# A change to a kernel

A Trainium2 kernel in Tile for eight cores. Each change is traced through the code before it is run; then its result is given, and at the end why.

## The inputs

From the reference program:

~~~python
D_MODEL = 1024
BATCH = 1
SEQ = 512
DEPTH = 2
CHUNK = 64
EPS = 1e-6
NEG_INF = -1e30
ATTN_HEADS = 8
ATTN_KV_HEADS = 2
ATTN_GROUP = ATTN_HEADS // ATTN_KV_HEADS
ATTN_HEAD_DIM = 64
ATTN_WIDTH = ATTN_HEADS * ATTN_HEAD_DIM
ATTN_KV_WIDTH = ATTN_KV_HEADS * ATTN_HEAD_DIM
WINDOW = 128
WINDOW_CHUNKS = WINDOW // CHUNK
BAND = WINDOW_CHUNKS * CHUNK
NUM_BUCKETS = 32
MAX_DISTANCE = 128
POOL_WIDTH = D_MODEL // 2
POOL_WINDOWS = (2, 4, 8, 16)
POOL_GROUPS = len(POOL_WINDOWS)
POOL_GROUP_DIM = POOL_WIDTH // POOL_GROUPS
SSM_WIDTH = D_MODEL
SSM_HEAD_DIM = 64
SSM_HEADS = SSM_WIDTH // SSM_HEAD_DIM
SSM_GROUPS = 4
SSM_HEADS_PER_GROUP = SSM_HEADS // SSM_GROUPS
SSM_STATE = 128
SSM_CONV = 4
SSM_CHUNK = CHUNK
SSM_CONV_DIM = SSM_WIDTH + 2 * SSM_GROUPS * SSM_STATE
N_BRANCHES = 3
IN_WIDTH = sum(IN_SPLITS)
kernel_name = "hybrid_gated_streaming_block"
_drawn_inputs = setup_float32
def setup_float32(seed: int = 0) -> dict:
    key = jax.random.key(0)
    ks = jax.random.split(key, 24)
    f32 = jnp.float32
    def nrm(k, shape, sc):
        return jax.random.normal(k, shape, f32) * sc
    dt0 = jnp.exp(jax.random.uniform(ks[12], (DEPTH, SSM_HEADS), f32, float(np.log(1e-3)), float(np.log(1e-1))))
    return {
        'x': nrm(ks[0], (BATCH, SEQ, D_MODEL), 1.0),
        'c': nrm(ks[1], (BATCH, D_MODEL), 1.0),
        'w_ada': nrm(ks[2], (DEPTH, D_MODEL, 3 * D_MODEL), 0.5 * D_MODEL ** -0.5),
        'b_ada': nrm(ks[3], (DEPTH, 3 * D_MODEL), 0.02),
        'norm_w': 1.0 + nrm(ks[4], (DEPTH, D_MODEL), 0.02),
        'w_in': nrm(ks[5], (DEPTH, D_MODEL, IN_WIDTH), D_MODEL ** -0.5),
        'rel_bias': nrm(ks[6], (NUM_BUCKETS, ATTN_HEADS), 0.5),
        'attn_sinks': nrm(ks[7], (DEPTH, ATTN_HEADS), 1.0),
        'pool_w': nrm(ks[8], (DEPTH, POOL_GROUPS, POOL_GROUP_DIM, POOL_GROUP_DIM), POOL_GROUP_DIM ** -0.5),
        'pool_scale': 1.0 + nrm(ks[9], (DEPTH, POOL_WIDTH), 0.1),
        'conv_w': nrm(ks[10], (DEPTH, SSM_CONV, SSM_CONV_DIM), SSM_CONV ** -0.5),
        'conv_b': nrm(ks[11], (DEPTH, SSM_CONV_DIM), 0.02),
        'dt_bias': dt0 + jnp.log(-jnp.expm1(-dt0)),
        'a_log': jnp.log(jax.random.uniform(ks[13], (DEPTH, SSM_HEADS), f32, 1.0, 16.0)),
        'd_skip': 1.0 + nrm(ks[14], (DEPTH, SSM_HEADS), 0.1),
        'ssm_norm_w': 1.0 + nrm(ks[15], (DEPTH, SSM_WIDTH), 0.02),
        'w_pa': nrm(ks[16], (DEPTH, ATTN_WIDTH, D_MODEL), ATTN_WIDTH ** -0.5),
        'w_pb': nrm(ks[17], (DEPTH, POOL_WIDTH, D_MODEL), POOL_WIDTH ** -0.5),
        'w_pc': nrm(ks[18], (DEPTH, SSM_WIDTH, D_MODEL), SSM_WIDTH ** -0.5),
        'w_out': nrm(ks[19], (DEPTH, D_MODEL, D_MODEL), D_MODEL ** -0.5),
        'final_norm_w': 1.0 + nrm(ks[20], (D_MODEL,), 0.02),
    }
def setup_float32(seed=0):
    import zlib
    import numpy as np
    out = dict(_drawn_inputs(seed))
    spreads = {}
    factors = {'norm_w': 6.944,
     'rel_bias': 4.758,
     'attn_sinks': 8.0,
     'pool_scale': 4.02,
     'conv_b': 64.0,
     'd_skip': 200.0,
     'ssm_norm_w': 192.149,
     'final_norm_w': 27.304,
     'a_log': 2.864}
    for name, (base, spread) in spreads.items():
        noise = np.random.default_rng([zlib.crc32(name.encode()), seed]).standard_normal(out[name].shape)
        drawn = base * np.exp(spread * noise) if base else spread * noise
        out[name] = __import__('jax').numpy.asarray(drawn.astype(out[name].dtype))
    for name, factor in factors.items():
        out[name] = (out[name] * factor).astype(out[name].dtype)
    return out
def setup_inputs():
    return {k: jnp.asarray(v).astype(jnp.bfloat16) for k, v in setup_float32(0).items()}
~~~

## The kernel

This version passes the check below.

~~~python
import numpy as np
import ml_dtypes
from concourse import bass, mybir
AF = mybir.ActivationFunctionType
OP = mybir.AluOpType
AX = mybir.AxisListType
BF = mybir.dt.bfloat16
F32 = mybir.dt.float32
EIGHT = ("core_a", "core_b", "hbm")
ALL = [list(range(8))]
EPS = 1e-6
def input_shard_spec():
    return {
        "x": (None, EIGHT, None),
        "w_ada": (None, None, EIGHT),
        "b_ada": (None, EIGHT),
        "rel_bias": (None, EIGHT),
        "attn_sinks": (None, EIGHT),
        "dt_bias": (None, EIGHT),
        "a_log": (None, EIGHT),
        "d_skip": (None, EIGHT),
    }
def _consts():
    i = np.arange(128)
    ident = np.eye(128)
    tri = (i[:, None] <= i[None, :]).astype(np.float64)
    upper = (i[:, None] > i[None, :]).astype(np.float64)
    neg = np.where(i[:, None] > i[None, :], -1e30, 0.0)
    ones = np.ones((128, 128))
    return np.concatenate([ident, tri, upper, neg, ones], axis=1).astype(ml_dtypes.bfloat16)
def _pool_tables():
    out = np.zeros((4, 128, 3, 128))
    s = np.arange(128)[:, None]
    t = np.arange(128)[None, :]
    for g, w in enumerate((2, 4, 8, 16)):
        band = ((s <= t) & (s > t - w)).astype(np.float64)
        eye = (s == t).astype(np.float64)
        out[g, :, 0] = band / np.minimum(t + 1, w) - eye
        out[g, :, 1] = band / w - eye
        out[g, :, 2] = ((s - 128) > t - w).astype(np.float64) / w
    return out.astype(ml_dtypes.bfloat16)
def _bucket_onehot():
    rel = np.arange(256) - 127
    half, max_exact = 16, 8
    ret = (rel > 0).astype(np.int32) * half
    n = np.abs(rel)
    large = max_exact + (np.log(np.maximum(n, 1) / max_exact) / np.log(128 / max_exact) * (half - max_exact)).astype(np.int32)
    large = np.minimum(large, half - 1)
    b = ret + np.where(n < max_exact, n, large)
    return (np.arange(32)[:, None] == b[None, :]).astype(ml_dtypes.bfloat16)
def kernel(tc, ins, outs):
    nc = tc.nc
    from contextlib import ExitStack
    ET = mybir.EngineType
    with ExitStack() as st:
        sb = st.enter_context(tc.sbuf_pool(name="sb", bufs=1))
        wk = st.enter_context(tc.sbuf_pool(name="wk", bufs=1))
        pp = st.enter_context(tc.psum_pool(name="pp", bufs=1))
        st.enter_context(tc.manual_schedule(engines={ET.PE, ET.Activation, ET.DVE, ET.Pool, ET.SP}))
        _body(tc, nc, ins, outs, sb, wk, pp)
def _body(tc, nc, ins, outs, sb, wk, pp):
    V, S, G, T = nc.vector, nc.scalar, nc.gpsimd, nc.tensor
    SYNC = mybir.DependencyInfo(mybir.DependencyClass.Sync, mybir.DependencyReason.DATA)
    def bc3(ap, n, t=64):
        return ap.unsqueeze(2).to_broadcast([ap.shape[0], n, t])
    c_d = nc.inline_tensor(_consts(), name="k_consts")
    pool_d = nc.inline_tensor(_pool_tables(), name="k_pool")
    oh_d = nc.inline_tensor(_bucket_onehot(), name="k_onehot")
    f_d = nc.dram_tensor("k_fscratch", [64, 256], BF)
    ccol = sb.tile([128, 8], BF, name="ccol")
    bcol = sb.tile([128, 2, 3], BF, name="bcol")
    x_rows = sb.tile([64, 1024], BF, name="x_rows")
    cst = sb.tile([128, 640], BF, name="cst")
    ada = [sb.tile([128, 8, 384], BF, name=f"ada{l}") for l in range(2)]
    rows = sb.tile([128, 128], BF, name="rows")
    rows2 = sb.tile([32, 128], BF, name="rows2")
    bc_bf = sb.tile([128, 16], BF, name="bc_bf")
    ptab = sb.tile([128, 3, 128], BF, name="ptab")
    oh = sb.tile([32, 256], BF, name="oh")
    rb = sb.tile([32, 1], BF, name="rb")
    def row_bcast(t, off, n, npart):
        return bass.AP(tensor=t, offset=off, ap=[[0, npart], [1, n]])
    def ada_src(l, h):
        return ins["w_ada"][l].rearrange("(k p) c -> p k c", p=128)[:, 4 * h:4 * h + 4, :]
    nc.sync.dma_start(out=ada[0][:, 0:4], in_=ada_src(0, 0))
    nc.sync.dma_start(out=ada[0][:, 4:8], in_=ada_src(0, 1))
    nc.sync.dma_start(out=x_rows[:], in_=ins["x"][0])
    pid = nc.sync.partition_id()
    pg = nc.gpsimd.partition_id()
    pg2 = nc.gpsimd.snap(pg // 2)
    pid2 = nc.sync.snap(pid // 2)
    pid4 = nc.sync.snap(pid // 4)
    S.dma_start(out=ccol[:], in_=ins["c"][0].rearrange("(r f) -> f r", f=128))
    S.dma_start(out=cst[:], in_=c_d[:, :])
    S.dma_start(out=bcol[:], in_=ins["b_ada"].rearrange("l (r f) -> f l r", f=128))
    junk = sb.tile([128, 512], BF, name="junk")
    V.memset(junk[:], 0.0)
    V.memset(rows[:], 0.0)
    V.memset(rows2[:], 0.0)
    V.memset(bc_bf[:], 0.0)
    Ve = sb.tile([128, 4, 64], BF, name="Ve")
    V.memset(Ve[64:128, 0, :], 0.0)
    eps = sb.tile([128, 1], F32, name="eps")
    V.memset(eps[:], EPS)
    S.preload_act_table_set("silu_and_others")
    G.dma_start(out=rows[14:30, :], in_=ins["norm_w"].rearrange("l (r f) -> (l r) f", f=128))
    G.dma_start(out=rows[30:46, :], in_=ins["ssm_norm_w"].rearrange("l (r f) -> (l r) f", f=128))
    G.dma_start(out=rows[46:54, :], in_=ins["final_norm_w"].rearrange("(r f) -> r f", f=128))
    for rep in range(2):
        G.dma_start(out=rows[84:100, 64 * rep:64 * rep + 64], in_=ins["pool_scale"].rearrange("l (r f) -> (l r) f", f=64))
    ident = cst[:, 0:128]
    tri = cst[:, 128:256]
    upper = cst[:, 256:384]
    ones = cst[:, 512:640]
    w_in = ins["w_in"]
    W = []
    pieces = []
    def piece(dst, src):
        pieces.append((dst, src))
    for l in range(2):
        wv = w_in[l].rearrange("(k p) c -> p k c", p=128)
        w = {}
        for nm, n in (("A", 258), ("x", 128), ("BC", 256), ("z", 128), ("gg", 128), ("gl", 384)):
            w[nm] = sb.tile([128, 8, n], BF, name=f"w{nm}{l}")
        w["pool"] = sb.tile([128, 8, 128], BF, name=f"wpool{l}")
        for nm in ("ab", "c", "o"):
            w[nm] = sb.tile([128, 8, 1024], BF, name=f"w{nm}", tag=f"w{nm}")
        W.append(w)
        piece(w["A"][:, :, 192:256], wv[:, :, bass.ds(1280 + pid * 64, 64)])
        piece(w["A"][:, :, 64:192], (wv, 512 + pid4 * 64, 128, 64))
        piece(w["A"][:, :, 256:258], wv[:, :, bass.ds(5376 + pid * 2, 2)])
        piece(w["A"][:, :, 0:64], wv[:, :, bass.ds(pid * 64, 64)])
        piece(w["x"][:], wv[:, :, bass.ds(3328 + pid * 128, 128)])
        piece(w["BC"][:, :, 0:128], wv[:, :, bass.ds(4352 + pid2 * 128, 128)])
        piece(w["BC"][:, :, 128:256], wv[:, :, bass.ds(4864 + pid2 * 128, 128)])
        piece(w["gg"][:], (wv, 768 + pid * 64, 1024, 64))
        piece(w["z"][:], wv[:, :, bass.ds(2304 + pid * 128, 128)])
        for h in range(2):
            piece(w["gl"][:, 4 * h:4 * h + 4], wv[:, 4 * h:4 * h + 4, bass.ds(5392 + pid * 384, 384)])
        piece(w["pool"][64:128], ins["pool_w"][l].rearrange("g (h c) d -> c (g h) d", h=2))
        for p0, nm in ((64, "w_pb"), (0, "w_pa")):
            sv = ins[nm][l].rearrange("(r p) n -> p r n", p=64)
            for h in range(2):
                piece(w["ab"][p0:p0 + 64, 4 * h:4 * h + 4], sv[:, 4 * h:4 * h + 4])
        for nm, src in (("c", "w_pc"), ("o", "w_out")):
            sv = ins[src][l].rearrange("(r p) n -> p r n", p=128)
            for h in range(4):
                piece(w[nm][:, 2 * h:2 * h + 2], sv[:, 2 * h:2 * h + 2])
        if l == 0:
            for h in range(2):
                piece(ada[1][:, 4 * h:4 * h + 4], ada_src(1, h))
    fed = [0]
    def feed(n, after=None):
        for _ in range(n):
            if fed[0] >= len(pieces):
                return
            dst, src = pieces[fed[0]]
            fed[0] += 1
            if isinstance(src, tuple):
                wv, off, step, n_ = src
                src = wv[:, :, bass.ds(off, step + n_)].rearrange("p k c -> p k c")
                a = src[:, :, 0:n_]
                b = src[:, :, step:step + n_]
                half = dst.shape[2] // 2
                for d_, s_ in ((dst[:, :, 0:half], a), (dst[:, :, half:], b)):
                    i = nc.sync.dma_start(out=d_, in_=s_)
                    if after is not None:
                        tc.add_manual_dep(i.ins, after.ins.name, SYNC, reason="meter")
                continue
            i = nc.sync.dma_start(out=dst, in_=src)
            if after is not None:
                tc.add_manual_dep(i.ins, after.ins.name, SYNC, reason="meter")
    feed(2)
    XC = ((0, 4), (4, 6), (6, 8))
    HC = ((0, 2), (2, 4), (4, 8))
    r_mod = [sb.tile([128, 8, 3], F32, name=f"r_mod{l}") for l in range(2)]
    r_h = [[sb.tile([128, 8, b - a, 64], BF, name=f"r_h{l}{i}") for i, (a, b) in enumerate(HC)] for l in range(2)]
    r_ab = [sb.tile([128, 8, 128], BF, name=f"r_ab{l}") for l in range(2)]
    r_y = [sb.tile([128, 8, 64], BF, name=f"r_y{l}") for l in range(2)]
    r_g = [sb.tile([128, 8, 192], BF, name=f"r_g{l}") for l in range(2)]
    r_o = sb.tile([128, 8, 512], BF, name="r_o")
    shared = [t[:] for t in r_mod + r_h[0] + r_h[1] + r_ab + r_y + r_g + [r_o]]
    with tc.collective(replica_groups=ALL, shared_outs=shared, sems=18) as cc:
        sem_i = [0]
        def exch(dst, src, **kw):
            sem = cc.sems[sem_i[0]]
            sem_i[0] += 1
            cc.remote_dma_broadcast_einops(dst, src, remote_sem=sem, **kw)
            cc.wait_inc(sem, 16, acquire=[dst])
        def gather(dst, src):
            f = "f" if len(src.shape) == 2 else "f g"
            exch(dst, src, repeat=f"R p {f} -> S p R {f}")
        def alltoall(dst, src):
            exch(dst, src, rearrange="R P S F -> S P R F")
        def bank(i, shape=(128, 512), dt=F32):
            return pp.tile(list(shape), dt, name=f"b{i}", tag=f"b{i}", bufs=1)
        def warm(n):
            p = bank(7)
            for _ in range(n):
                T.matmul(p[:], lhsT=junk[:, 0:128], rhs=junk[:], start=True, stop=True)
        warm(8)
        cf = sb.tile([128, 8], F32, name="cf")
        S.activation(cf[:], ccol[:], AF.Silu)
        S.preload_act_table_set("natural_log_exp_and_others")
        cact = sb.tile([128, 8, 2], BF, name="cact")
        V.tensor_copy(cact[:, :, 0], cf[:])
        V.tensor_tensor(out=cact[:, :, 1], in0=cf[:], in1=cact[:, :, 0], op=OP.subtract)
        S.dma_start(out=rb[:], in_=ins["rel_bias"][:, :])
        S.dma_start(out=oh[:], in_=oh_d[:, :])
        mods = {}
        pcol = sb.tile([128, 128], F32, name="pcol")
        def modulation(l):
            mp = bank(3, (128, 3, 2))
            for j in range(3):
                for k in range(8):
                    T.matmul(mp[:, j, :], lhsT=ada[l][:, k, 128 * j:128 * j + 128], rhs=cact[:, k, :],
                             start=(k == 0), stop=(k == 7))
            ms = wk.tile([128, 3], F32, name=f"ms{l}")
            V.tensor_tensor(out=ms[:], in0=mp[:, :, 0], in1=bcol[:, l, :], op=OP.add)
            i = V.tensor_tensor(out=ms[:], in0=mp[:, :, 1], in1=ms[:], op=OP.add)
            gather(r_mod[l][:], ms[:])
            return i
        def mod_finish(l):
            mt = r_mod[l][:].rearrange("p r j -> p (r j)")
            A = sb.tile([128, 8], F32, name=f"A{l}")
            V.scalar_tensor_tensor(out=A[:], in0=mt[:, 8:16], scalar=1.0, in1=pcol[:, 14 + 8 * l:22 + 8 * l],
                                   op0=OP.add, op1=OP.mult)
            gt = sb.tile([128, 8], F32, name=f"gt{l}")
            V.tensor_scalar(out=gt[:], in0=mt[:, 16:24], scalar1=0.5, scalar2=None, op0=OP.mult)
            mods[l] = (A, mt[:, 0:8], gt)
        xT = sb.tile([128, 8, 64], F32, name="xT")
        def rstd_of(sq, idx, n):
            rp = bank(1, (128, n, 64))
            for g in range(n):
                for i, k in enumerate(idx[g]):
                    T.matmul(rp[:, g, :], lhsT=ones, rhs=sq[:, k, :], start=(i == 0), stop=(i == len(idx[g]) - 1))
            return rp
        def rstd_fin(rp, n, cnt):
            lt = wk.tile([128, n, 64], F32, name=f"lt{n}")
            S.activation(lt[:], rp[:], AF.Ln, scale=1.0 / cnt, bias=eps[:, 0:1])
            rs = wk.tile([128, n, 64], F32, name=f"rs{n}")
            S.activation(rs[:], lt[:], AF.Exp, scale=-0.5)
            return rs
        def x_stat():
            sq = wk.tile([128, 8, 64], BF, name="sq")
            for a, b in XC:
                S.activation(sq[:, a:b], xT[:, a:b], AF.Square)
            return rstd_of(sq, [range(8)], 1)
        i_mod0 = modulation(0)
        feed(2, i_mod0)
        xt_ps = bank(5, (128, 8, 64), BF)
        for k in range(8):
            T.transpose(xt_ps[:, k, :], x_rows[:, 128 * k:128 * k + 128], ident[0:64, 0:64])
        V.tensor_copy(xT[:], xt_ps[:])
        pcol_ps = bank(4, (128, 128), BF)
        T.transpose(pcol_ps[:], rows[:], ident)
        V.tensor_copy(pcol[:], pcol_ps[:])
        rp0 = x_stat()
        rs0 = rstd_fin(rp0, 1, 1024)
        feed(1, i_mod0)
        offs = (pg * 128, 1024 + pg2 * 128, 1536 + pg2 * 128)
        for gi in range(3):
            G.dma_start(out=rows2[8 * gi:8 * gi + 8, :],
                        in_=ins["conv_w"].rearrange("l t c -> (l t) c")[:, bass.ds(offs[gi], 128)])
            G.dma_start(out=rows2[24 + 2 * gi:26 + 2 * gi, :], in_=ins["conv_b"][:, bass.ds(offs[gi], 128)])
        S.dma_start(out=bc_bf[:, 0:2], in_=row_bcast(ins["attn_sinks"], 0, 2, 128))
        S.dma_start(out=bc_bf[:, 2:6], in_=row_bcast(ins["dt_bias"], 0, 4, 128))
        S.dma_start(out=bc_bf[:, 6:10], in_=row_bcast(ins["a_log"], 0, 4, 128))
        S.dma_start(out=bc_bf[:, 10:14], in_=row_bcast(ins["d_skip"], 0, 4, 128))
        F_ps = bank(3, (64, 256))
        T.matmul(F_ps[:], lhsT=rb[:, 0:1].to_broadcast([32, 64]), rhs=oh[:], start=True, stop=True)
        F_sb = sb.tile([64, 256], BF, name="F_sb")
        S.copy(F_sb[:], F_ps[:])
        S.dma_start(out=f_d[:, :], in_=F_sb[:])
        bias = sb.tile([128, 4, 128], BF, name="bias")
        def toep(off, n):
            return bass.AP(tensor=f_d, offset=off, ap=[[255, 64], [1, n]])
        b1 = sb.tile([128, 128], BF, name="b1")
        warm(7)
        mod_finish(0)
        def norm_xa(A):
            xa = wk.tile([128, 8, 64], F32, name="xa")
            V.tensor_tensor(out=xa[:], in0=xT[:], in1=bc3(A, 8), op=OP.mult)
            return xa
        def emit_h(l, xa, shift, rs):
            for i, (a, b) in enumerate(HC):
                hs = wk.tile([128, b - a, 64], BF, name=f"hs{i}")
                V.tensor_tensor(out=xa[:, a:b], in0=xa[:, a:b], in1=rs[:].to_broadcast([128, b - a, 64]), op=OP.mult)
                mods["h"] = V.tensor_tensor(out=hs[:], in0=xa[:, a:b], in1=bc3(shift[:, a:b], b - a), op=OP.add)
                gather(r_h[l][i][:], hs[:])
        emit_h(0, norm_xa(mods[0][0][:]), mods[0][1], rs0)
        G.dma_start(out=b1[0:64, 0:64], in_=toep(127, 64))
        G.dma_start(out=b1[0:64, 64:128], in_=toep(63, 64))
        G.dma_start(out=b1[64:128, 0:128], in_=toep(63, 128))
        feed(2, mods["h"])
        nc.sync.dma_start(out=ptab[:], in_=pool_d[bass.ds(pid2, 1)].rearrange("g p a b -> (g p) a b"))
        warm(3)
        pcol2_ps = bank(6, (128, 32), BF)
        T.transpose(pcol2_ps[:], rows2[:], ident[0:32, 0:32])
        pcol2 = sb.tile([128, 32], F32, name="pcol2")
        V.tensor_copy(pcol2[:], pcol2_ps[:])
        bc = sb.tile([128, 16], F32, name="bc")
        V.tensor_copy(bc[:], bc_bf[:])
        negA = sb.tile([128, 4], F32, name="negA")
        S.activation(negA[:], bc[:, 6:10], AF.Exp)
        V.tensor_scalar(out=negA[:], in0=negA[:], scalar1=-1.0, scalar2=None, op0=OP.mult)
        G.tensor_copy(bias[:], b1[:].unsqueeze(1).to_broadcast([128, 4, 128]))
        G.memset(bias[0:64, 0, 64:128], -1e30)
        ddg = [sb.tile([128, 128], BF, name=f"ddg{l}") for l in range(2)]
        def layer(l):
            w = W[l]
            gt = mods[l][2]
            rh = r_h[l]
            def hk(k):
                for i, (a, b) in enumerate(HC):
                    if k < b:
                        return rh[i][:, :, k - a, :]
            def proj(wt, c0, p, ks=range(8)):
                for k in ks:
                    proj.last = T.matmul(p[:], lhsT=wt[:, k, c0:c0 + 128], rhs=hk(k), start=(k == 0), stop=(k == 7))
                return p
            tmp = [bank(0), bank(1)]
            px, pB, pC, qk = bank(2), bank(3), bank(4), bank(5)
            def tmx(ks):
                for b in range(4):
                    pv = tmp[b // 2][:, 130 * (b % 2):130 * (b % 2) + 130]
                    for k in ks:
                        for e in range(2):
                            T.matmul(pv[64 * e:64 * e + 64, :], lhsT=hk(k)[:, 2 * b + e, :], rhs=w["A"][:, k, 128:258],
                                     start=(k == 0 and b % 2 == 0), stop=(k == 7), skip_group_check=True)
            klo, khi = range(4), range(4, 8)
            tmx(range(2))
            proj(w["x"], 0, px, range(2))
            tmx(range(2, 4))
            proj(w["x"], 0, px, range(2, 4))
            feed(2, proj.last)
            proj(w["x"], 0, px, khi)
            feed(1, proj.last)
            tmx(khi)
            proj(w["BC"], 0, pB)
            feed(2, proj.last)
            proj(w["BC"], 128, pC)
            feed(2, proj.last)
            proj(w["A"], 0, qk)
            feed(2, proj.last)
            def conv_a(p, gi):
                bcl = 24 + 2 * gi + l
                c3 = 8 * gi + 4 * l + 3
                acc = wk.tile([128, 512], F32, name=f"acc{gi}")
                S.activation(acc[:], p[:], AF.Identity, scale=pcol2[:, c3:c3 + 1], bias=pcol2[:, bcl:bcl + 1])
                return acc
            def conv_t(p, acc, gi, ts=(2, 1, 0)):
                for t in ts:
                    sft = 3 - t
                    ct = 8 * gi + 4 * l + t
                    V.scalar_tensor_tensor(out=acc[:, sft:512], in0=p[:, 0:512 - sft], scalar=pcol2[:, ct:ct + 1],
                                           in1=acc[:, sft:512], op0=OP.mult, op1=OP.add)
            def silu(acc, gi):
                a = wk.tile([128, 512], BF, name=f"act{gi}")
                S.activation(a[:], acc[:], AF.Silu)
                return a
            acx = conv_a(px, 0)
            conv_t(px, acx, 0, (2,))
            dtx = wk.tile([128, 4, 2], F32, name="dtx")
            for half in range(2):
                hs_ = slice(2 * half, 2 * half + 2)
                pv = tmp[half][:, 0:260].rearrange("p (b c) -> p b c", b=2)
                V.tensor_tensor(out=dtx[:, hs_, :], in0=pv[:, :, 128:130],
                                in1=bc[:, 2 + 2 * l:4 + 2 * l].unsqueeze(1).to_broadcast([128, 2, 2]), op=OP.add)
            dab = wk.tile([128, 8], F32, name="dab")
            x8 = dtx[:].rearrange("p b h -> p (b h)")
            S.activation(dab[:], x8, AF.Abs)
            S.activation(dab[:], dab[:], AF.Exp, scale=-1.0)
            S.activation(dab[:], dab[:], AF.Ln, bias=1.0)
            conv_t(px, acx, 0, (1,))
            vu = wk.tile([128, 4, 128], BF, name="vu")
            for half in range(2):
                pv = tmp[half][:, 0:260].rearrange("p (b c) -> p b c", b=2)
                S.copy(vu[:, 2 * half:2 * half + 2, :], pv[:, :, 0:128])
            dt = wk.tile([128, 4, 2], F32, name="dt")
            V.scalar_tensor_tensor(out=dt[:].rearrange("p b h -> p (b h)"), in0=x8, scalar=0.0, in1=dab[:], op0=OP.max, op1=OP.add)
            dA = wk.tile([128, 4, 2], F32, name="dA")
            V.tensor_tensor(out=dA[:], in0=dt[:], in1=negA[:, 2 * l:2 * l + 2].unsqueeze(1).to_broadcast([128, 4, 2]), op=OP.mult)
            dh = wk.tile([128, 2, 4, 2], BF, name="dh")
            V.tensor_copy(dh[:, 0], dA[:])
            V.tensor_tensor(out=dh[:, 1], in0=dA[:], in1=dh[:, 0], op=OP.subtract)
            dhv = [dh[:, i].rearrange("p b h -> p (b h)") for i in range(2)]
            UA = wk.tile([128, 2, 8, 128], BF, name="UA")
            for i in range(2):
                G.tensor_tensor(out=UA[:, i], in0=upper.unsqueeze(1).to_broadcast([128, 8, 128]),
                                in1=dhv[i].unsqueeze(2).to_broadcast([128, 8, 128]), op=OP.mult)
            conv_t(px, acx, 0, (0,))
            G.tensor_copy(Ve[0:64, :, :], vu[0:64, :, 0:64])
            G.tensor_copy(Ve[64:128, 1:4, :], vu[64:128, 0:3, 0:64])
            if l == 0:
                for ll in range(2):
                    for h in range(2):
                        hp = slice(64 * h, 64 * h + 64)
                        G.tensor_scalar(out=ddg[ll][hp], in0=ident[hp], scalar1=bc[hp, 10 + 2 * ll + h:11 + 2 * ll + h],
                                        scalar2=None, op0=OP.mult)
            acB = conv_a(pB, 1)
            conv_t(pB, acB, 1)
            acC = conv_a(pC, 2)
            conv_t(pC, acC, 2)
            qT = wk.tile([64, 512], BF, name="qT")
            kT = wk.tile([64, 512], BF, name="kT")
            S.activation(qT[:], qk[0:64, :], AF.Copy, scale=0.125)
            S.copy(kT[:], qk[64:128, :])
            dsm = bank(6, (128, 18))
            for i in range(2):
                d = dhv[i]
                for t, c0 in ((1, 0), (2, 2), (3, 6)):
                    T.matmul(dsm[:, c0:c0 + 2 * t], lhsT=upper, rhs=d[:, 0:2 * t], start=(i == 0 and t == 1), stop=False,
                             skip_group_check=True)
                for c, m in ((2, 1), (6, 1), (6, 2), (8, 2)):
                    T.matmul(dsm[:, c:c + 2], lhsT=ones, rhs=d[:, 2 * m:2 * m + 2], start=False, stop=False, skip_group_check=True)
                T.matmul(dsm[:, 12:18], lhsT=tri, rhs=d[:, 2:8], start=False, stop=(i == 1), skip_group_check=True)
            dec = wk.tile([128, 18], F32, name="dec")
            S.activation(dec[:], dsm[:], AF.Exp)
            eac = dec[:, 12:18].rearrange("p (b h) -> p b h", h=2)
            DC = []
            for h in range(2):
                p = bank(7 * (1 - h))
                for b in range(4):
                    for i in range(2):
                        i_d = T.matmul(p[:, 128 * b:128 * b + 128], lhsT=UA[:, i, 2 * b + h, :], rhs=tri,
                                       start=(i == 0), stop=(i == 1))
                e = wk.tile([128, 512], BF, name=f"DC{h}")
                S.activation(e[:], p[:], AF.Exp)
                DC.append(e)
            feed(1, i_d)
            sp = bank(1)
            sv = sp[:].rearrange("p (b j) -> p b j", b=4)
            T.matmul(sp[:], lhsT=ident, rhs=bias[:].rearrange("p b j -> p (b j)"), start=True, stop=False)
            for b in range(4):
                q0 = qT[:, 128 * b:128 * b + 64]
                q1 = qT[:, 128 * b + 64:128 * b + 128]
                T.matmul(sv[0:64, b, 0:64], lhsT=q0, rhs=kT[:, 128 * b:128 * b + 64], start=False, stop=False)
                if b:
                    T.matmul(sv[0:64, b, 64:128], lhsT=q0, rhs=kT[:, 128 * b - 64:128 * b], start=False, stop=(b == 3))
                T.matmul(sv[64:128, b, :], lhsT=q1, rhs=kT[:, 128 * b:128 * b + 128], start=False, stop=(b == 3))
            mx = wk.tile([128, 4], F32, name="mx")
            V.tensor_reduce(out=mx[:], in_=sv, op=OP.max, axis=AX.X)
            nm_ = wk.tile([128, 4], F32, name="nm")
            V.tensor_scalar(out=nm_[:], in0=mx[:], scalar1=bc[:, l:l + 1], scalar2=-1.0, op0=OP.max, op1=OP.mult)
            S.preload_act_table_set("silu_and_others")
            xa_ = silu(acx, 0)
            Ba = silu(acB, 1)
            Ca = silu(acC, 2)
            gg = proj(w["gg"], 0, bank(2))
            feed(1, proj.last)
            tx = bank(6, (128, 4, 128), BF)
            for b in range(4):
                T.transpose(tx[:, b, :], xa_[:, 128 * b:128 * b + 128], ident)
            op_ = bank(4)
            for b in range(4):
                blk = op_[64:128, 128 * b:128 * b + 128]
                T.matmul(blk, lhsT=vu[:, b, 64:128], rhs=ptab[:, 0 if b == 0 else 1, :], start=True, stop=(b == 0))
                if b:
                    T.matmul(blk, lhsT=vu[:, b - 1, 64:128], rhs=ptab[:, 2, :], start=False, stop=True)
            tb = bank(0, (128, 4, 128), BF)
            for b in range(4):
                T.transpose(tb[:, b, :], Ba[:, 128 * b:128 * b + 128], ident)
            cb = bank(7)
            for b in range(4):
                i_c = T.matmul(cb[:, 128 * b:128 * b + 128], lhsT=Ba[:, 128 * b:128 * b + 128], rhs=Ca[:, 128 * b:128 * b + 128],
                               start=True, stop=True)
            feed(1, i_c)
            zp = proj(w["z"], 0, bank(3), klo)
            Bt = wk.tile([128, 4, 128], BF, name="Bt")
            S.copy(Bt[:], tb[:])
            xc = wk.tile([128, 4, 2, 64], BF, name="xc")
            V.tensor_tensor(out=xc[:], in0=tx[:].rearrange("p b (h q) -> p b h q", h=2),
                            in1=dt[:].unsqueeze(3).to_broadcast([128, 4, 2, 64]), op=OP.mult)
            xd = wk.tile([128, 6, 2, 64], BF, name="xd")
            for t, c0 in ((1, 0), (2, 1), (3, 3)):
                V.tensor_tensor(out=xd[:, c0:c0 + t], in0=xc[:, 0:t],
                                in1=dec[:, 2 * c0:2 * c0 + 2 * t].rearrange("p (b h) -> p b h", h=2).unsqueeze(3).to_broadcast([128, t, 2, 64]),
                                op=OP.mult)
            cbm = wk.tile([128, 4, 128], BF, name="cbm")
            V.tensor_tensor(out=cbm[:], in0=cb[:].rearrange("p (b t) -> p b t", b=4),
                            in1=tri.unsqueeze(1).to_broadcast([128, 4, 128]), op=OP.mult)
            Wt = []
            for h in range(2):
                wt = wk.tile([128, 512], BF, name=f"Wt{h}")
                V.tensor_tensor(out=wt[:], in0=cbm[:].rearrange("p b t -> p (b t)"), in1=DC[h][:], op=OP.mult)
                Wt.append(wt)
            sgg = wk.tile([128, 512], BF, name="sgg")
            S.activation(sgg[:], gg[:], AF.Silu)
            s_ab = wk.tile([128, 8, 128], BF, name="s_ab")
            G.tensor_copy(s_ab[64:128, :, 64:128], sgg[64:128, :].rearrange("p (s t) -> p s t", s=8))
            i_p = S.copy(s_ab[64:128, :, 0:64], op_[64:128, :].rearrange("p (s t) -> p s t", s=8))
            alltoall(r_ab[l][64:128], s_ab[64:128])
            feed(1, i_p)
            stp = bank(6)
            for t, c0 in ((1, 0), (2, 1), (3, 3)):
                for jb in range(t):
                    T.matmul(stp[:, 128 * (t - 1):128 * t], lhsT=Bt[:, jb, :], rhs=xd[:, c0 + jb].rearrange("p h q -> p (h q)"),
                             start=(jb == 0), stop=(jb == t - 1))
            proj(w["z"], 0, zp, khi)
            feed(1, proj.last)
            prev = wk.tile([128, 3, 128], BF, name="prev")
            S.copy(prev[:].rearrange("p b q -> p (b q)"), stp[:, 0:384])
            sz = wk.tile([128, 512], BF, name="sz")
            S.activation(sz[:], zp[:], AF.Silu)
            S.preload_act_table_set("exp_and_others")
            s_g = wk.tile([128, 8, 3, 64], BF, name="s_g")
            def g_out(j, p):
                return S.activation(s_g[:, :, j, :], p[:].rearrange("p (s t) -> p s t", s=8), AF.Tanh, scale=0.5)
            zo = bank(0)
            for b in range(1, 4):
                T.matmul(zo[:, 128 * (b - 1):128 * b], lhsT=Ca[:, 128 * b:128 * b + 128], rhs=prev[:, b - 1, :], start=True, stop=True)
            yp = bank(7)
            T.matmul(yp[:], lhsT=ddg[l][:], rhs=xa_[:], start=True, stop=False, skip_group_check=True)
            for b in range(4):
                for h in range(2):
                    o = yp[64 * h:64 * h + 64, 128 * b:128 * b + 128]
                    T.matmul(o, lhsT=xc[:, b, h, :], rhs=Wt[h][:, 128 * b:128 * b + 128], start=False, stop=False, skip_group_check=True)
            ze = wk.tile([128, 3, 2, 64], BF, name="ze")
            V.tensor_tensor(out=ze[:], in0=zo[:, 0:384].rearrange("p (b h q) -> p b h q", b=3, h=2),
                            in1=eac.unsqueeze(3).to_broadcast([128, 3, 2, 64]), op=OP.mult)
            for b in range(1, 4):
                T.matmul(yp[:, 128 * b:128 * b + 128], lhsT=ze[:, b - 1].rearrange("p h q -> p (h q)"), rhs=ident,
                         start=False, stop=(b == 3), skip_group_check=True)
            s_y = wk.tile([128, 8, 64], BF, name="s_y")
            i_y = V.tensor_tensor(out=s_y[:].rearrange("p s t -> p (s t)"), in0=yp[:], in1=sz[:], op=OP.mult)
            alltoall(r_y[l][:], s_y[:])
            feed(1, i_y)
            g0 = proj(w["gl"], 0, bank(5))
            P = wk.tile([128, 4, 128], BF, name="P")
            den = wk.tile([128, 4], F32, name="den")
            for b in range(4):
                S.activation(P[:, b, :], sv[:, b, :], AF.Exp, bias=nm_[:, b:b + 1], accum_out=den[:, b:b + 1])
            es = wk.tile([128, 4], F32, name="es")
            S.activation(es[:], nm_[:], AF.Exp, bias=bc[:, l:l + 1])
            V.tensor_tensor(out=den[:], in0=den[:], in1=es[:], op=OP.add)
            V.reciprocal(den[:], den[:])
            for b in range(4):
                V.tensor_scalar(out=P[:, b, :], in0=P[:, b, :], scalar1=den[:, b:b + 1], scalar2=None, op0=OP.mult)
            ry = r_y[l]
            sqy = wk.tile([128, 8, 64], BF, name="sq")
            S.activation(sqy[:], ry[:], AF.Square)
            g_out(0, g0)
            g1 = proj(w["gl"], 128, bank(2), klo)
            pt_ps = bank(1, (128, 4, 128), BF)
            for b in range(4):
                T.transpose(pt_ps[:, b, :], P[:, b, :], ident)
            PT = wk.tile([128, 4, 128], BF, name="PT")
            V.tensor_copy(PT[:], pt_ps[:])
            proj(w["gl"], 128, g1, khi)
            feed(1, proj.last)
            for b in range(4):
                T.matmul(op_[0:64, 128 * b:128 * b + 64], lhsT=Ve[:, b, :], rhs=PT[:, b, 0:64], start=True, stop=True)
                T.matmul(op_[0:64, 128 * b + 64:128 * b + 128], lhsT=vu[:, b, 0:64], rhs=PT[:, b, 64:128], start=True, stop=True)
            g_out(1, g1)
            i_ab = V.tensor_tensor(out=s_ab[0:64, :, 0:64], in0=op_[0:64, :].rearrange("p (s t) -> p s t", s=8),
                                   in1=sgg[0:64, :].rearrange("p (s t) -> p s t", s=8), op=OP.mult)
            alltoall(r_ab[l][0:64, :, 0:64], s_ab[0:64, :, 0:64])
            g2 = proj(w["gl"], 256, bank(3), klo)
            rab = r_ab[l]
            rg = r_g[l][:].rearrange("p r (j t) -> p (r j) t", j=3)
            mxp = bank(0)
            mv = mxp[64:128, :].rearrange("p (r t) -> p r t", r=8)
            for g in range(4):
                for ho in range(2):
                    for hi in range(2):
                        T.matmul(mv[:, 2 * g + ho, :], lhsT=w["pool"][64:128, 2 * g + hi, 64 * ho:64 * ho + 64],
                                 rhs=rab[64:128, 2 * g + hi, 0:64], start=(hi == 0), stop=(hi == 1))
            rpy = rstd_of(sqy, [(2 * g, 2 * g + 1) for g in range(4)], 4)
            proj(w["gl"], 256, g2, khi)
            yb = wk.tile([128, 8, 64], BF, name="yb")
            V.tensor_tensor(out=yb[64:128], in0=mv, in1=bc3(pcol[64:128, 84 + 8 * l:92 + 8 * l], 8), op=OP.mult)
            V.tensor_tensor(out=yb[64:128], in0=yb[64:128], in1=rab[64:128, :, 64:128], op=OP.mult)
            yn = wk.tile([128, 8, 64], BF, name="yn")
            V.tensor_tensor(out=yn[:], in0=ry[:], in1=bc3(pcol[:, 30 + 8 * l:38 + 8 * l], 8), op=OP.mult)
            i_g = g_out(2, g2)
            S.preload_act_table_set("natural_log_exp_and_others")
            alltoall(r_g[l][:], s_g[:].rearrange("p s j t -> p s (j t)"))
            feed(3, i_g)
            rs = rstd_fin(rpy, 4, 256)
            pa, pb = bank(2), bank(4)
            for m in range(8):
                for r in range(8):
                    T.matmul(pa[:, 64 * m:64 * m + 64], lhsT=w["ab"][0:64, r, 128 * m:128 * m + 128], rhs=rab[0:64, r, 0:64],
                             start=(r == 0), stop=(r == 7))
                    i_pb = T.matmul(pb[:, 64 * m:64 * m + 64], lhsT=w["ab"][64:128, r, 128 * m:128 * m + 128], rhs=yb[64:128, r, :],
                                    start=(r == 0), stop=(r == 7))
            feed(1, i_pb)
            V.tensor_tensor(out=yn[:].rearrange("p (g h) t -> p g h t", h=2), in0=yn[:].rearrange("p (g h) t -> p g h t", h=2),
                            in1=rs[:].unsqueeze(2).to_broadcast([128, 4, 2, 64]), op=OP.mult)
            pcs = [bank(7), bank(5)]
            for m in range(8):
                for r in range(8):
                    i_pc = T.matmul(pcs[m // 4][:, 64 * (m % 4):64 * (m % 4) + 64], lhsT=w["c"][:, r, 128 * m:128 * m + 128],
                                    rhs=yn[:, r, :], start=(r == 0), stop=(r == 7))
            ma = wk.tile([128, 8, 64], F32, name="ma")
            mb = wk.tile([128, 8, 64], F32, name="xa")
            mc = wk.tile([128, 8, 64], F32, name="mc")
            mrg = [wk.tile([128, 4, 64], BF, name=f"mrg{h}") for h in range(2)]
            def gated(o, p, b, h):
                hm = slice(4 * h, 4 * h + 4)
                V.scalar_tensor_tensor(out=o[:, hm], in0=rg[:, b + 4 * h:b + 4 * h + 4, :], scalar=1.0,
                                       in1=p.rearrange("p (m t) -> p m t", m=4), op0=OP.add, op1=OP.mult)
            for h in range(2):
                hm = slice(4 * h, 4 * h + 4)
                hc = slice(256 * h, 256 * h + 256)
                gated(ma, pa[:, hc], 0, h)
                gated(mb, pb[:, hc], 8, h)
                V.tensor_tensor(out=ma[:, hm], in0=ma[:, hm], in1=mb[:, hm], op=OP.add)
            for h in range(2):
                hm = slice(4 * h, 4 * h + 4)
                gated(mc, pcs[h][:, 0:256], 16, h)
                i_m = V.tensor_tensor(out=mrg[h][:], in0=mc[:, hm], in1=ma[:, hm], op=OP.add)
            feed(3, i_m)
            po = [bank(0), bank(6)]
            for kh in range(2):
                if kh == 1 and l == 0:
                    feed(1, modulation(1))
                for m in range(8):
                    for k in range(4 * kh, 4 * kh + 4):
                        T.matmul(po[m // 4][:, 64 * (m % 4):64 * (m % 4) + 64], lhsT=w["o"][:, k, 128 * m:128 * m + 128],
                                 rhs=mrg[kh][:, k % 4, :], start=(k == 0 and m % 4 == 0), stop=(k == 7), skip_group_check=True)
            for a, b in XC:
                dx = wk.tile([128, b - a, 64], F32, name=f"dx{a}")
                V.tensor_tensor(out=dx[:], in0=po[a // 4][:, 64 * (a % 4):64 * (a % 4) + 64 * (b - a)].rearrange("p (m t) -> p m t", m=b - a),
                                in1=bc3(gt[:, a:b], b - a), op=OP.mult)
                V.tensor_tensor(out=xT[:, a:b], in0=xT[:, a:b], in1=dx[:], op=OP.add)
            rsx = rstd_fin(x_stat(), 1, 1024)
            if l == 0:
                mod_finish(1)
                emit_h(1, norm_xa(mods[1][0][:]), mods[1][1], rsx)
                feed(2, mods["h"])
                warm(8)
            return rsx
        layer(0)
        rsx = layer(1)
        ot_ps = bank(2, (128, 4, 128), BF)
        of = wk.tile([128, 8, 64], BF, name="yn")
        xa = norm_xa(pcol[:, 46:54])
        s_o = sb.tile([128, 512], BF, name="s_o")
        for h in range(2):
            hm = slice(4 * h, 4 * h + 4)
            hp = slice(64 * h, 64 * h + 64)
            V.tensor_tensor(out=of[:, hm], in0=xa[:, hm], in1=rsx[:].to_broadcast([128, 4, 64]), op=OP.mult)
            for k in range(4 * h, 4 * h + 4):
                T.transpose(ot_ps[hp, k % 4, :], of[:, k, :], ident)
            V.tensor_copy(s_o[hp], ot_ps[hp].rearrange("p k d -> p (k d)"))
            gather(r_o[hp], s_o[hp])
    ov = outs[0][0].rearrange("(r p) (h d) -> h p r d", p=64, h=2)
    for h in range(2):
        nc.sync.dma_start(out=ov[h], in_=r_o[64 * h:64 * h + 64])
~~~

## The check

Each version is built for the chip and then run in the instruction-level simulator with its race detector on. The run must end, and the outputs must be finite and agree with the reference within bounds. A version can fail by a data race, a semaphore race, a deadlock, NaN or inf, wrong values, a read of memory that it has not written, or a refusal by the build. The simulator fills memory that was never written with NaN and refuses most reads of bytes that still belong to an earlier tile. Tile gives a tile its slot at its first write; tiles of one tag take their slots in the order in which the code first writes them, while other ready work may be reordered; a deadlock over slots is found when the kernel is built.

## Change 1, to the kernel above

~~~diff
--- before.py
+++ after.py
@@ -138,14 +138,16 @@
         for h in range(2):
             piece(w["gl"][:, 4 * h:4 * h + 4], wv[:, 4 * h:4 * h + 4, bass.ds(5392 + pid * 384, 384)])
         piece(w["pool"][64:128], ins["pool_w"][l].rearrange("g (h c) d -> c (g h) d", h=2))
+        def full(nm, src):
+            sv = ins[src][l].rearrange("(r p) n -> p r n", p=128)
+            for h in range(4):
+                piece(w[nm][:, 2 * h:2 * h + 2], sv[:, 2 * h:2 * h + 2])
+        full("c", "w_pc")
         for p0, nm in ((64, "w_pb"), (0, "w_pa")):
             sv = ins[nm][l].rearrange("(r p) n -> p r n", p=64)
             for h in range(2):
                 piece(w["ab"][p0:p0 + 64, 4 * h:4 * h + 4], sv[:, 4 * h:4 * h + 4])
-        for nm, src in (("c", "w_pc"), ("o", "w_out")):
-            sv = ins[src][l].rearrange("(r p) n -> p r n", p=128)
-            for h in range(4):
-                piece(w[nm][:, 2 * h:2 * h + 2], sv[:, 2 * h:2 * h + 2])
+        full("o", "w_out")
         if l == 0:
             for h in range(2):
                 piece(ada[1][:, 4 * h:4 * h + 4], ada_src(1, h))
@@ -538,9 +540,9 @@
             for b in range(4):
                 V.tensor_scalar(out=P[:, b, :], in0=P[:, b, :], scalar1=den[:, b:b + 1], scalar2=None, op0=OP.mult)
             ry = r_y[l]
+            g_out(0, g0)
             sqy = wk.tile([128, 8, 64], BF, name="sq")
             S.activation(sqy[:], ry[:], AF.Square)
-            g_out(0, g0)
             g1 = proj(w["gl"], 128, bank(2), klo)
             pt_ps = bank(1, (128, 4, 128), BF)
             for b in range(4):
@@ -559,6 +561,7 @@
             g2 = proj(w["gl"], 256, bank(3), klo)
             rab = r_ab[l]
             rg = r_g[l][:].rearrange("p r (j t) -> p (r j) t", j=3)
+            rpy = rstd_of(sqy, [(2 * g, 2 * g + 1) for g in range(4)], 4)
             mxp = bank(0)
             mv = mxp[64:128, :].rearrange("p (r t) -> p r t", r=8)
             for g in range(4):
@@ -566,51 +569,47 @@
                     for hi in range(2):
                         T.matmul(mv[:, 2 * g + ho, :], lhsT=w["pool"][64:128, 2 * g + hi, 64 * ho:64 * ho + 64],
                                  rhs=rab[64:128, 2 * g + hi, 0:64], start=(hi == 0), stop=(hi == 1))
-            rpy = rstd_of(sqy, [(2 * g, 2 * g + 1) for g in range(4)], 4)
             proj(w["gl"], 256, g2, khi)
+            yn = wk.tile([128, 8, 64], BF, name="yn")
+            V.tensor_tensor(out=yn[:], in0=ry[:], in1=bc3(pcol[:, 30 + 8 * l:38 + 8 * l], 8), op=OP.mult)
+            S.preload_act_table_set("natural_log_exp_and_others")
+            rs = rstd_fin(rpy, 4, cnt=256)
+            S.preload_act_table_set("exp_and_others")
+            V.tensor_tensor(out=yn[:].rearrange("p (g h) t -> p g h t", h=2), in0=yn[:].rearrange("p (g h) t -> p g h t", h=2),
+                            in1=rs[:].unsqueeze(2).to_broadcast([128, 4, 2, 64]), op=OP.mult)
             yb = wk.tile([128, 8, 64], BF, name="yb")
             V.tensor_tensor(out=yb[64:128], in0=mv, in1=bc3(pcol[64:128, 84 + 8 * l:92 + 8 * l], 8), op=OP.mult)
             V.tensor_tensor(out=yb[64:128], in0=yb[64:128], in1=rab[64:128, :, 64:128], op=OP.mult)
-            yn = wk.tile([128, 8, 64], BF, name="yn")
-            V.tensor_tensor(out=yn[:], in0=ry[:], in1=bc3(pcol[:, 30 + 8 * l:38 + 8 * l], 8), op=OP.mult)
             i_g = g_out(2, g2)
             S.preload_act_table_set("natural_log_exp_and_others")
             alltoall(r_g[l][:], s_g[:].rearrange("p s j t -> p s (j t)"))
             feed(3, i_g)
-            rs = rstd_fin(rpy, 4, 256)
-            pa, pb = bank(2), bank(4)
-            for m in range(8):
-                for r in range(8):
-                    T.matmul(pa[:, 64 * m:64 * m + 64], lhsT=w["ab"][0:64, r, 128 * m:128 * m + 128], rhs=rab[0:64, r, 0:64],
-                             start=(r == 0), stop=(r == 7))
-                    i_pb = T.matmul(pb[:, 64 * m:64 * m + 64], lhsT=w["ab"][64:128, r, 128 * m:128 * m + 128], rhs=yb[64:128, r, :],
-                                    start=(r == 0), stop=(r == 7))
-            feed(1, i_pb)
-            V.tensor_tensor(out=yn[:].rearrange("p (g h) t -> p g h t", h=2), in0=yn[:].rearrange("p (g h) t -> p g h t", h=2),
-                            in1=rs[:].unsqueeze(2).to_broadcast([128, 4, 2, 64]), op=OP.mult)
             pcs = [bank(7), bank(5)]
             for m in range(8):
                 for r in range(8):
                     i_pc = T.matmul(pcs[m // 4][:, 64 * (m % 4):64 * (m % 4) + 64], lhsT=w["c"][:, r, 128 * m:128 * m + 128],
                                     rhs=yn[:, r, :], start=(r == 0), stop=(r == 7))
-            ma = wk.tile([128, 8, 64], F32, name="ma")
-            mb = wk.tile([128, 8, 64], F32, name="xa")
-            mc = wk.tile([128, 8, 64], F32, name="mc")
+            pab = [bank(2), bank(4)]
+            for m in range(8):
+                mc_ = 64 * (m % 4)
+                for r in range(8):
+                    T.matmul(pab[m // 4][:, mc_:mc_ + 64], lhsT=w["ab"][0:64, r, 128 * m:128 * m + 128], rhs=rab[0:64, r, 0:64],
+                             start=(r == 0), stop=(r == 7))
+                    i_pb = T.matmul(pab[m // 4][:, 256 + mc_:320 + mc_], lhsT=w["ab"][64:128, r, 128 * m:128 * m + 128],
+                                    rhs=yb[64:128, r, :], start=(r == 0), stop=(r == 7))
+            feed(1, i_pb)
             mrg = [wk.tile([128, 4, 64], BF, name=f"mrg{h}") for h in range(2)]
-            def gated(o, p, b, h):
-                hm = slice(4 * h, 4 * h + 4)
-                V.scalar_tensor_tensor(out=o[:, hm], in0=rg[:, b + 4 * h:b + 4 * h + 4, :], scalar=1.0,
+            def gated(nm, p, b, h):
+                o = wk.tile([128, 4, 64], F32, name=f"{nm}{h}")
+                V.scalar_tensor_tensor(out=o[:], in0=rg[:, b + 4 * h:b + 4 * h + 4, :], scalar=1.0,
                                        in1=p.rearrange("p (m t) -> p m t", m=4), op0=OP.add, op1=OP.mult)
+                return o
+            mc = [gated("mc", pcs[h][:, 0:256], 16, h) for h in range(2)]
             for h in range(2):
-                hm = slice(4 * h, 4 * h + 4)
-                hc = slice(256 * h, 256 * h + 256)
-                gated(ma, pa[:, hc], 0, h)
-                gated(mb, pb[:, hc], 8, h)
-                V.tensor_tensor(out=ma[:, hm], in0=ma[:, hm], in1=mb[:, hm], op=OP.add)
-            for h in range(2):
-                hm = slice(4 * h, 4 * h + 4)
-                gated(mc, pcs[h][:, 0:256], 16, h)
-                i_m = V.tensor_tensor(out=mrg[h][:], in0=mc[:, hm], in1=ma[:, hm], op=OP.add)
+                ma = gated("ma", pab[h][:, 0:256], 0, h)
+                V.tensor_tensor(out=ma[:], in0=ma[:], in1=mc[h][:], op=OP.add)
+                mb = gated("mb", pab[h][:, 256:512], 8, h)
+                i_m = V.tensor_tensor(out=mrg[h][:], in0=mb[:], in1=ma[:], op=OP.add)
             feed(3, i_m)
             po = [bank(0), bank(6)]
             for kh in range(2):
@@ -625,18 +624,20 @@
                 V.tensor_tensor(out=dx[:], in0=po[a // 4][:, 64 * (a % 4):64 * (a % 4) + 64 * (b - a)].rearrange("p (m t) -> p m t", m=b - a),
                                 in1=bc3(gt[:, a:b], b - a), op=OP.mult)
                 V.tensor_tensor(out=xT[:, a:b], in0=xT[:, a:b], in1=dx[:], op=OP.add)
-            rsx = rstd_fin(x_stat(), 1, 1024)
             if l == 0:
                 mod_finish(1)
-                emit_h(1, norm_xa(mods[1][0][:]), mods[1][1], rsx)
+            rpx = x_stat()
+            xa_n = norm_xa(mods[1][0][:] if l == 0 else pcol[:, 46:54])
+            rsx = rstd_fin(rpx, 1, 1024)
+            if l == 0:
+                emit_h(1, xa_n, mods[1][1], rsx)
                 feed(2, mods["h"])
                 warm(8)
-            return rsx
+            return rsx, xa_n
         layer(0)
-        rsx = layer(1)
+        rsx, xa = layer(1)
         ot_ps = bank(2, (128, 4, 128), BF)
         of = wk.tile([128, 8, 64], BF, name="yn")
-        xa = norm_xa(pcol[:, 46:54])
         s_o = sb.tile([128, 512], BF, name="s_o")
         for h in range(2):
             hm = slice(4 * h, 4 * h + 4)
~~~

### Trace

1. The diff in order.
   - Pieces: `full("c", "w_pc")` now precedes the four `ab` pieces; `o` stays after them. Tags `wc`, `wab`, `wo`.
   - `g_out(0, g0)` moves ahead of the `sqy` Square.
   - `rpy = rstd_of(...)` (bank 1) moves ahead of the pool matmuls (bank 0).
   - `yn`, `rstd_fin(rpy, 4, cnt=256)` and the multiply by `rs` move ahead of `yb` and `g_out(2, g2)`, with two more table preloads.
   - `pcs` (banks 7, 5) now runs before the `ab` matmuls. Those now write `pab = [bank(2), bank(4)]`, split by `m // 4`, with the attention product in columns 0:256 and the pool product in 256:512.
   - `ma`, `mb`, `mc` become half tiles `ma0` to `mc1`; `mb` leaves tag `xa`.
   - `norm_xa` and `mod_finish(1)` move around `x_stat`; `layer` returns `xa_n` too.

2. Do the moved pieces still arrive before use? Layer 0 has 12 pieces up to `pool`, then c 12–15, ab 16–19, o 20–23, ada 24–25; layer 1 begins at 26. The feeds before `layer(0)` give 2+2+1+2 = 7, the five at the projections 9 more, so 16. The DC, gg, cb, i_p, z, i_y and gl feeds take the count to 23, and `feed(3, i_g)` to 26. All of c, ab, o and ada[1] are therefore issued before `pcs`, `pab`, `po` and `modulation(1)` are written in the code. Layer 0 ends at 33; layer 1's c (38–41), ab (42–45) and o (46–49) all come in layer 1, after layer 0's readers of those slots. Its i_g feed again finishes the list. No slot cycle arises.

3. Can the moved `rstd_of` block PE? Its bank 1 was `pt_ps`, whose reader is `V.tensor_copy(PT[:], pt_ps[:])`, earlier on DVE. Its operand `sqy` is written by ScalarE after `g_out(0, g0)`, which needs only `g0`, and after `r_y` arrives. Neither depends on a later PE instruction. The chain runs one way.

4. Does the new ScalarE order pick a wrong table or a cycle? Ln and Exp follow `natural_log_exp_and_others`; `exp_and_others` is then restored before the Tanh of `g_out(2, g2)`. The Trainium skill's ScalarE page lists tanh in that set and both exp and ln in the other. The third preload leaves the Ln set for the later `rstd_fin`. On DVE the multiply of `yn` by `rs` waits for ScalarE, which waits for `rpy` on PE; PE does not need `yb` before that. This closes.

5. Do the half tiles fit? SBUF is near its limit, so in bytes per partition, rounding to 32: `sb` is 17536 (through `rb`) + 1568 (`junk`, `Ve`, `eps`) + 94272 (weights) + 37056 (receive buffers) + 6304 (the rest) = 156736. `wk` before the change is 53184. The total is 209920 against about 212,800. `ma` and `mc` at 2048 each become six tiles of 1024, so +2048: 211968. It fits with about 800 bytes left.

6. Who writes `xa_n`? `norm_xa` writes tag `xa` from `xT` after the `dx` loop. In layer 0 its factor is `mods[1][0]`, written by the `mod_finish(1)` just before; in layer 1 it is `pcol[:, 46:54]`, from the opening. The tail uses the returned tile and no other `xa` allocation falls between. This closes.

7. Are the pieces of `pab` read from the right columns? For m=0, `mc_`=0: attention 0:64, pool 256:320. For m=3: 192:256 and 448:512. For m=4, the second bank at 0:64. The gates read `pab[h][:, 0:256]` and `256:512`. The indices match. Bank 2's earlier `g1` is read by `g_out(1, g1)`, and bank 4's `op_` by `i_p` and `i_ab`, so the old contents are released.

8. What do the written bits do in `pab[0]`? A bank has 2 KiB = 512 fp32, so both halves are one bank. At m=0, r=0 the first matmul writes columns 0:64 with `start=(r == 0)` true: bits cleared over the bank, then 0:64 set. The next writes 256:320, also with start true. The Trainium skill's PSUM page states that such a matmul clears the bits of the whole bank on the quadrants written, here all four, though not the data. So the bits of 0:64 are now clear while that group is open.

9. At r=1 the attention matmul has start false and finds 0:64 clear, so it overwrites: the r=0 product is lost. Bits are then set; r=2 to r=7 add. The pool group keeps all eight terms, since no start follows its own within that m. At m=1 the start pair repeats: columns 64:128 lose r=0 likewise; finished columns keep their data. m=3 and m=7 behave the same. Every output block of the attention projection thus lacks r=0, one head of eight, in both layers.

10. Did the old code have this? `pa` was bank 2 and `pb` bank 4, so the two starts cleared different banks. In `po`, with interleaved groups in one bank, start is set only for `k == 0 and m % 4 == 0`. Here no such guard stands, nor `skip_group_check=True`; whether the group check objects to a start inside an open group is not visible.

11. A second issue in the same lines: the attention operand lies in partitions 0:64 and the pool operand in 64:128, two row tiles, now writing one bank alternately. The Trainium skill says TensorE writes from different row tiles into one bank may collide, and queue order alone does not separate them. Whether the race detector follows overlap within the one engine is not shown.

12. Weighing: steps 2 to 7 close. The lost r=0 term happens on every schedule, is finite, and removes an eighth of a projection that feeds `mrg` and the residual, beyond rounding. The row tile collision or a group check could stop the run sooner, but neither is settled by the printed lines. The forecast is wrong values, with a bank conflict as the nearest alternative.

Verdict before the run: it gives wrong values (chance of passing: 4 in 100).

### Result

The version failed with a data race.

~~~text
concourse.bass_interp.WorkerRaceCondition: Worker process crashed during simulation: 4 (exit code 1)
Worker 4 raised bass_rust.PsumBankConflict: PSUM bank conflict (core 3): PE WRITE(b2_835) and the earlier PE WRITE(b2_835) both use PSUM bank 7, partitions 0-31, and nothing orders them: the earlier instruction is PE instruction #764 and engine PE is only synchronized with PE instructions through #626. PSUM collision: two Tensor Engine matmuls from different row tiles (stationary operands at SBUF partitions 0 and 64, tiling mode 64x128) write the same PSUM bank quadrant (partitions 0-127 and 0-127) without ordering. The PE array runs different row tiles of one tiling mode concurrently; on trn2 [cut]
Prior Instruction I-837 :  PE Matmult wait:S[DMAHOSTGEN3_88]>=32 out=[dt.float32@b2_835_set:[[512, 128], [1, 64]]] in=[dt.bfloat16@r_ab0_173_set:[[1024, 64], [1, 64]], dt.bfloat16@wab_149_set:[[8192, 64], [1, 128]]] start_tensor_calc=True stop_tensor_calc=False tile_size=(64, 128) tile_position=(0, 0) ldweights=False  layer=timed_kernel
Current Instruction I-838 :  PE Matmult wait:S[DVE_88]>=62 out=[dt.float32@b2_835_set+256:[[512, 128], [1, 64]]] in=[dt.bfloat16@yb_759_set+32768:[[512, 64], [1, 64]], dt.bfloat16@wab_149_set+524288:[[8192, 64], [1, 128]]] start_tensor_calc=True stop_tensor_calc=False tile_size=(64, 128) tile_position=(64, 0) ldweights=False  layer=timed_kernel
Prior Instruction Traceback:
File "kernel.py", line 60, in kernel
_body(tc, nc, ins, outs, sb, wk, pp)
File "kernel.py", line 637, in _body
layer(0)
File "kernel.py", line 596, in layer
T.matmul(pab[m // 4][:, mc_:mc_ + 64], lhsT=w["ab"][0:64, r, 128 * m:128 * m + 128], rhs=rab[0:64, r, 0:64],
~~~

## Trying a fix

Step 11 found this fault: I-837 and I-838 are the `m=0`, `r=0` attention and pool matmuls, stationary at partitions 0 and 64, both in tile `b2_835`. Separate banks per product and half also end the lost term of steps 8 and 9.

~~~diff
--- before.py
+++ after.py
@@ -591,4 +591,5 @@
                                     rhs=yn[:, r, :], start=(r == 0), stop=(r == 7))
             pab = [bank(2), bank(4)]
+            ppl = [bank(1), bank(3)]
             for m in range(8):
                 mc_ = 64 * (m % 4)
@@ -596,5 +597,5 @@
                     T.matmul(pab[m // 4][:, mc_:mc_ + 64], lhsT=w["ab"][0:64, r, 128 * m:128 * m + 128], rhs=rab[0:64, r, 0:64],
                              start=(r == 0), stop=(r == 7))
-                    i_pb = T.matmul(pab[m // 4][:, 256 + mc_:320 + mc_], lhsT=w["ab"][64:128, r, 128 * m:128 * m + 128],
+                    i_pb = T.matmul(ppl[m // 4][:, mc_:mc_ + 64], lhsT=w["ab"][64:128, r, 128 * m:128 * m + 128],
                                     rhs=yb[64:128, r, :], start=(r == 0), stop=(r == 7))
             feed(1, i_pb)
@@ -609,5 +610,5 @@
                 ma = gated("ma", pab[h][:, 0:256], 0, h)
                 V.tensor_tensor(out=ma[:], in0=ma[:], in1=mc[h][:], op=OP.add)
-                mb = gated("mb", pab[h][:, 256:512], 8, h)
+                mb = gated("mb", ppl[h][:, 0:256], 8, h)
                 i_m = V.tensor_tensor(out=mrg[h][:], in0=mb[:], in1=ma[:], op=OP.add)
             feed(3, i_m)
~~~

Each of the four banks now has one row tile and one open group at a time. Bank 1 held `rpy`, read by `rstd_fin`; bank 3 held `g2`, read by `g_out(2, g2)`; both reads precede the new writes. `modulation(1)` and `x_stat` take the banks back after the `mb` reads, without a cycle. The tags exist, so no space is added. What remains is a later fault that the early stop hid. Chance of passing: 91 in 100.

The patched version passed the check.

The pass confirms that the full check accepts the kernel with four banks; the patched version was not run on a chip. The patch cures the fault by giving each row tile its own banks, and keeps the split by `m // 4`. It gives up the packing of both products into one bank: the pool matmuls that write `bank(3)` now also wait for `g_out(2, g2)` to read `g2`. The read of `rpy` by `rstd_fin` adds no new wait, because the `pcs` matmuls ahead of them on PE already need `rs`.

## Why change 1 failed

The deciding rule is in the Trainium skill's PSUM page: different row tiles of one tiling mode may run at once, and software must order them when they share a bank and quadrant. Disjoint columns do not separate them. The old `pa, pb = bank(2), bank(4)` kept them apart.

A chip is harmed too: the page reports PSUM_COLLISION, status 1004, at four or more fp32 columns, and these matmuls write 64. This kernel on a chip: not run.

The trace in hindsight. Step 11 found the pair but left it open: "Whether the race detector follows overlap within the one engine is not shown." Step 12 then ranked it below the lost r=0 term. It was assumed without checking that the detector might pass writes of a single engine, although step 11 itself cited the rule that queue order does not order different row tiles. The printed code alone showed the shared bank, on every schedule of the PE queue.

Order mattered as well. The conflict is met between the two r=0 matmuls, while the term is lost only at r=1, so the run ends before it.

Steps 8 and 9 agree with the PSUM page's rule on start flags, but no run reached the lost term. The patched version does not have it, because the two open groups now sit in different banks. The feed counts of step 2 recount correctly.

To carry over. When a change merges PSUM tiles, compare the start partitions of the stationary operands of every pair of matmuls that now share a bank and a 32-partition quadrant of it: different row tiles of one tiling mode need separate banks or an ordering there, whatever columns they write. Check next whether a start flag of one group falls inside another group open in that bank and quadrant.
